# A change to a kernel

A Trainium2 kernel in Tile. Each change is traced through the code before it is run; then its result is given, and at the end why.

## The inputs

From the reference program:

~~~python
D_MODEL = 1024
BATCH = 1
SEQ = 512
DEPTH = 1
N_META = 16
D_SSD = D_MODEL
D_CONF = D_MODEL
D_MIX = D_SSD + D_CONF
SSD_HEADDIM = 64
SSD_HEADS = D_SSD // SSD_HEADDIM
SSD_GROUPS = 4
SSD_HPG = SSD_HEADS // SSD_GROUPS
SSD_STATE = 128
SSD_CONV = 4
SSD_CHUNK = 128
D_XBC = D_SSD + 2 * SSD_GROUPS * SSD_STATE
CONF_KERNEL = 31
D_IN = D_SSD + D_XBC + SSD_HEADS + 2 * D_CONF
PEER_HEADS = 8
PEER_NKEYS = 128
PEER_EXPERTS = PEER_NKEYS * PEER_NKEYS
PEER_DKEY = 256
PEER_TOPK = 16
PEER_BLOCK = 256
EPS = 1e-5
HEAD_DIM = 64
N_Q_HEADS = 8
N_KV_HEADS = 2
Q_REP = N_Q_HEADS // N_KV_HEADS
ATTN_WIDTH = N_Q_HEADS * HEAD_DIM
KV_WIDTH = N_KV_HEADS * HEAD_DIM
WINDOW = 128
ATTN_BLOCK = 128
N_GMLP_GROUPS = 8
GMLP_WIDTH = D_MODEL - ATTN_WIDTH
GMLP_GROUP_DIM = GMLP_WIDTH // N_GMLP_GROUPS
CHUNK = 128
MIX_WIDTH = ATTN_WIDTH + GMLP_WIDTH
IN_WIDTH = ATTN_WIDTH + 2 * KV_WIDTH + 2 * GMLP_WIDTH
N_EXPERTS = 32
TOP_K = 4
D_FF = D_MODEL
SWIGLU_LIMIT = 7.0
SWIGLU_ALPHA = 1.702
def setup_inputs(seed=0):
    out = dict(first_inputs(seed))
    for name, value in second_inputs(seed + 1).items():
        if name != "x":
            out[name + "_2"] = value
    return out
def setup_inputs(seed=0):
    import zlib
    import numpy as np
    out = dict(_drawn_inputs(seed))
    spreads = {}
    factors = {'ssd_conv_b': 2.778,
     'ssd_D': 10.657,
     'conf_conv_b': 3.146,
     'conf_ln_g': 2.779,
     'conf_ln_b': 5.152,
     'b_in_2': 3.62,
     'sinks_2': 49.815,
     'ln_v_g_2': 6.527,
     'ln_v_b_2': 24.121,
     'b_spatial_2': 4.153,
     'b_router_2': 4.347,
     'b_gate_2': 8.0,
     'b_up_2': 8.0,
     'b_down_2': 6.364,
     'ln2_b_2': 2.852,
     'ssd_norm_w': 2.751,
     'norm_ffn_w': 2.884,
     'b_out_2': 2.699}
    for name, (base, spread) in spreads.items():
        noise = np.random.default_rng([zlib.crc32(name.encode()), seed]).standard_normal(out[name].shape)
        drawn = base * np.exp(spread * noise) if base else spread * noise
        out[name] = __import__('jax').numpy.asarray(drawn.astype(out[name].dtype))
    for name, factor in factors.items():
        out[name] = (out[name] * factor).astype(out[name].dtype)
    return out
~~~

## The kernel

This version passes the check below. Parts that the changes do not touch are left out, as marked.

~~~python
from contextlib import ExitStack
import numpy as np
import concourse.bass as bass
import concourse.tile as tile
from concourse import mybir
F32 = mybir.dt.float32
F32R = mybir.dt.float32r
BF = mybir.dt.bfloat16
I32 = mybir.dt.int32
U32 = mybir.dt.uint32
AF = mybir.ActivationFunctionType
OP = mybir.AluOpType
# ... lines 13 to 30 left out
def layout(i):
# ... lines 32 to 37 left out
    for j in range(8):
        cols.append(np.arange(3088 + 128 * j, 3088 + 128 * (j + 1)))
        cols.append(np.arange(4112 + 128 * j, 4112 + 128 * (j + 1)))
    cols.append(np.arange(2048, 3072))
    cols.append(np.arange(1024, 2048))
# ... lines 43 to 69 left out
    for n in ("gate", "up", "down"):
# ... lines 71 to 73 left out
                              f["b_out_2"][0], f["ln1_g_2"][0], f["ln1_b_2"][0], f["ln2_g_2"][0],
                              f["ln2_b_2"][0]])[None]
    o["w_q"] = f["peer_w_query"][0].reshape(8, 128, 16, 128).transpose(2, 1, 0, 3).reshape(16, 128, 1024)
    sk = np.stack([f["peer_sub_keys_1"][0], f["peer_sub_keys_2"][0]], axis=1)
    o["sk"] = sk.transpose(3, 0, 1, 2).reshape(128, 2048)
    o["w_dn"] = f["peer_w_down"][0]
# ... lines 80 to 88 stand in the diff
YEND = 128 * NBIG + 64 * (32 - NBIG)
A_R = (5.3, 5.1, 5.3)
A_NP = 5
A_F = (0, 2, 2, 2, 1, 1, 2, 2, 1, 1, 1, 1, 1, 1, 2, 2)
class K:
    def __init__(self, tc, A):
        self.tc = tc
        self.nc = tc.nc
        self.A = A
    def pool(self, st, name, bufs=1, space=None, side=None):
# ... lines 99 to 101 left out
        return st.enter_context(self.tc.tile_pool(name=name, bufs=bufs, **kw))
    def bank(self, name="ps"):
        return self.ps.tile([128, 512], F32, name=name, tag="ps")
    def mm3(self, ps, a, b, start, stop):
        nc = self.nc
        nc.tensor.matmul(ps, a[0], b[0], start=start, stop=False)
        nc.tensor.matmul(ps, a[0], b[1], start=False, stop=False)
        nc.tensor.matmul(ps, a[1], b[0], start=False, stop=stop)
    def setup(self, st):
        self.cp = self.pool(st, "cp")
        self.sm = self.pool(st, "sm")
        self.ps = self.pool(st, "ps", bufs=8, space=bass.MemoryType.PSUM)
# ... lines 114 to 119 left out
        self.smap = dp.tile([64, 128, 2 * NT], F32, name="smap")
        self.consts()
    def consts(self):
# ... lines 123 to 127 left out
        nc.gpsimd.affine_select(self.ident, ones, pattern=[[-1, 128]], compare_op=OP.is_equal, fill=0.0,
# ... lines 129 to 134 left out
        self.identb = c.tile([128, 128], BF, name="identb")
        nc.vector.tensor_copy(self.identb, self.ident)
        self.negb = c.tile([128, 128], BF, name="negb")
# ... lines 138 to 148 left out
    def rstd(self, *args, **kw):
        for _ in self.rstd_steps(*args, **kw):
            pass
    def rstd_steps(self, out, ss, scale, pool=None):
# ... lines 153 to 158 left out
        nc.vector.tensor_scalar(v, ss, scale, EPS, op0=OP.mult, op1=OP.add)
# ... lines 160 to 163 left out
        for _ in range(3):
# ... lines 165 to 175 left out
    def phase_a(self):
        nc, tc, A, h = self.nc, self.tc, self.A, self.h
# ... lines 178 to 188 left out
        CW = {0: tuple(w0.tile([128, 8, 256], F32R, name=n, bufs=1) for n in ("cw0h", "cw0l"))}
# ... lines 190 to 199 left out
        W, HL = {}, {}
        def wload(i):
            if i < 42:
                W[i] = ip.tile([128, 1024], F32, name="wf", bufs=3)
                if i >= 40:
                    k0 = 8 + 4 * (i - 40)
                    nc.sync.dma_start(W[i].rearrange("p (k f) -> p k f", k=4), A["w_o"][:, k0:k0 + 4, :256])
                elif 16 <= i < 24:
                    n, kk = divmod(i - 16, 4)
                    nc.sync.dma_start(W[i].rearrange("p (k f) -> p k f", k=2),
                                      A["w_z"][:, 2 * kk:2 * kk + 2, n * 512:(n + 1) * 512])
                else:
                    nc.sync.dma_start(W[i], A["w_ch"][i if i < 16 else i - 8])
        def wsplit(i):
            if i < 40:
                HL[i] = self.split(ip, W.pop(i), [128, 1024], "w", bufs=3, lo_eng=nc.gpsimd)
            elif i < 42:
                ks = slice(4 * (i - 40), 4 * (i - 39))
                w = W.pop(i).rearrange("p (k f) -> p k f", k=4)
                nc.scalar.copy(CW[0][0][:, ks], w)
                nc.gpsimd.tensor_sub(CW[0][1][:, ks], w, CW[0][0][:, ks])
        with ExitStack() as s2:
# ... lines 222 to 234 left out
            for t in (1, 2, 0, 3, 4):
                _, o, n = SP5[t]
# ... lines 237 to 239 left out
                for q in range(2):
# ... lines 241 to 245 left out
                    nc.scalar.copy(ut[:, 4 * q:4 * q + 4, o:o + n], p4)
# ... lines 247 to 254 left out
            nc.scalar.copy(rs[:, :272], p[0][:, :272])
            nc.vector.tensor_copy(rs[:, 272:], p[1][:, :256])
            for k in range(8):
                u = pp.tile([128, 528], F32, name="u", bufs=2)
                nc.vector.scalar_tensor_tensor(u, ut[:, k], self.c("nmw", k), rs, op0=OP.mult, op1=OP.mult)
                nc.scalar.copy(uh[:, k], u)
                (nc.vector if k % 3 == 1 else nc.gpsimd).tensor_tensor(ul[:, k], u, uh[:, k], op=OP.subtract)
            nc.scalar.copy(wdh, wdt)
# ... lines 263 to 265 left out
        HALF = (slice(0, 272), slice(272, 528))
        NP = A_NP
        dve, pool, done, summed = [], [], set(), []
# ... lines 269 to 280 left out
        def tap():
            while dve:
                g = dve.pop(0)
# ... lines 284 to 296 left out
        def offload(n):
            while n and pool:
                c = next(pool[0], None)
                if c is None:
                    pool.pop(0)
                elif c:
# ... lines 303 to 306 left out
        def decays():
# ... lines 308 to 311 left out
            elif scal is not None and scal not in dve:
                scal = None
                cum = self.ssd_cumsum(dta)
        def chunk(i):
            hi, lo = HL.pop(i)
            ps = (self.bank("pa")[:, :272], self.bank("pb")[:, :256])
            for k in range(8):
                ks = slice(k * 128, (k + 1) * 128)
                for q in range(2):
                    self.mm3(ps[q], (hi[:, ks], lo[:, ks]), (uh[:, k, HALF[q]], ul[:, k, HALF[q]]), k == 0, k == 7)
            return ps
        def conf(j, pa, pg):
            glu = glus[j % 5]
            sg = gp.tile([128, 528], F32, name="sg", bufs=4)
            for q in range(2):
                nc.scalar.activation(sg[:, HALF[q]], pg[q], AF.Sigmoid)
# ... lines 328 to 341 left out
            def on_pool():
                a2 = gp.tile([128, 512], F32, name="acc2", bufs=1)
                for q in range(31 - NP, 31):
                    tm = a2 if q == 31 - NP else gp.tile([128, 528], F32, name="sg", bufs=4)[:, :512]
                    nc.scalar.activation(tm, glu[:, 16 + q:528 + q], AF.Copy, scale=self.cv[:, o + q:o + q + 1])
# ... lines 347 to 357 left out
                summed.append(j)
                yield 1
            dve.append(on_dve())
            pool.append(on_pool())
        def xconv(j, pc):
            pre = pres[j % 2]
            jj = j + 8 if j < 8 else j - 8
            acc = gp.tile([128, 528], F32, name="acc", bufs=2)
            o = CV["scw"][0] + 4 * jj
            for q in range(2):
                nc.scalar.copy(pre[:, 3 + HALF[q].start:3 + HALF[q].stop], pc[q])
            nc.scalar.activation(acc, pre[:, :528], AF.Identity, bias=self.c("scb", jj), scale=self.cv[:, o:o + 1])
# ... lines 370 to 373 left out
            return lambda: nc.scalar.activation(xbc[:, jj, :], acc, AF.Silu)
# ... lines 375 to 394 left out
        for n in range(2):
            pz = [self.bank("pz") for _ in range(4)]
            for kk in range(4):
# ... lines 398 to 401 left out
                hi, lo = HL.pop(i)
                for k2 in range(2):
                    k = 2 * kk + k2
                    ks = slice(k2 * 512, (k2 + 1) * 512)
                    for t in range(4):
                        ts = slice(16 + t * 128, 144 + t * 128)
# ... lines 408 to 496 left out
        XT, BT, CB, XD, XW, LL, SS, Y = {}, {}, {}, {}, {}, {}, {}, {}
        def trans(c):
            _, o, n = SP5[c]
# ... lines 500 to 532 left out
        def state(c):
            n = SP5[c][2]
            Sn = SS[c + 1] = sp.tile([128, 1024], F32, name="S", bufs=2)
            S = SS.get(c)
# ... lines 537 to 549 left out
        def ymm(c, g):
            _, o, n = SP5[c]
            L = LL.pop((c, g))
            if g == 0:
                Y[c] = sp.tile([128, 1024], F32, name="y", bufs=1)
                nc.gpsimd.tensor_mul(v3(Y[c]), v3(XT[c]), self.r("dsk")[:, :, None].to_broadcast([128, 16, 64]))
            y = Y[c]
            py = self.bank("py")
            for q in range(4):
                hs = slice((4 * g + q) * 64, (4 * g + q + 1) * 64)
# ... lines 560 to 562 left out
            gs = slice(g * 256, (g + 1) * 256)
            yo = sp.tile([128, 256], F32, name="yo", bufs=2)
            nc.vector.tensor_mul(v3(yo), v3(py[:, 256:]), ea[:, c, 4 * g:4 * g + 4][:, :, None].to_broadcast([128, 4, 64]))
            nc.vector.tensor_add(yo, yo, py[:, :256])
# ... lines 567 to 569 left out
        def gnorm(c):
            y = Y[c]
# ... lines 572 to 586 left out
        for _ in norm:
# ... lines 588 to 593 left out
        def csplit(t):
            ts = slice(t * 128, (t + 1) * 128)
            nc.scalar.copy(clh[:, :, ts], cvo[:, :, ts])
            (nc.gpsimd if t % 2 else nc.vector).tensor_tensor(cll[:, :, ts], cvo[:, :, ts], clh[:, :, ts], op=OP.subtract)
# ... lines 598 to 603 left out
        at = [0]
        def cload(i):
            if i < 28 and i not in CF:
                q, kk = 1 + i // 4, i % 4
                half, n = divmod(q, 4)
                k0 = 2 * kk if half else 8 + 2 * kk
                CF[i] = wr.tile([128, 2, 256], F32, name="cwf", bufs=3)
                nc.sync.dma_start(CF[i], A["w_o"][:, k0:k0 + 2, n * 256:(n + 1) * 256])
        def csteps(n):
            while at[0] < min(n, 28):
# ... lines 614 to 621 left out
                hi, lo = CW[q]
                ks = slice(2 * kk, 2 * kk + 2)
                cload(i)
                w = CF.pop(i)
                nc.scalar.copy(hi[:, ks], w)
                nc.gpsimd.tensor_tensor(lo[:, ks], w, hi[:, ks], op=OP.subtract)
# ... lines 628 to 633 left out
        NG, cap = [0], [24]
        def group(q, t):
            hi, lo = CW[q]
            lh, ll = (clh, cll) if q < 4 else LH
            ts = slice(t * 128, (t + 1) * 128)
            p = self.bank("po")[:, :256]
            for k in range(8):
                self.mm3(p, (lh[:, k, ts], ll[:, k, ts]), (hi[:, k], lo[:, k]), k == 0, k == 7)
            hs = h[:, t, q % 4 * 256:(q % 4 + 1) * 256]
            nc.vector.tensor_add(hs, hs, p)
            NG[0] += 1
            csteps(min(NG[0] + 3, cap[0]))
# ... lines 646 to 670 left out
        def lhs(t):
# ... lines 672 to 674 left out
            for q in range(2):
# ... lines 676 to 682 left out
                ks = slice(4 * q, 4 * q + 4)
                nc.scalar.copy(lh[:, ks], f3(x))
                nc.gpsimd.tensor_sub(ll[:, ks], f3(x), lh[:, ks])
        n = 0
        for c in range(1, 5):
            if c < 4:
                state(c)
            for g in range(4):
# ... lines 691 to 697 left out
                for _ in range(A_F[n]):
# ... lines 699 to 704 left out
        for _ in fill:
# ... lines 706 to 709 left out
        for _ in fill:
# ... lines 711 to 790 left out
    def topk(self, bpool, pool, v, ix, idx, gate, pairs=None):
# ... lines 792 to 794 left out
        B4 = [128, 8, 16, 16]
        v_4 = lambda a: a.rearrange("p (h a b) -> p h a b", h=8, a=16)
        cand = big()
        nc.vector.tensor_tensor(v_4(cand), v4[:, :, 0, :][:, :, :, None].to_broadcast(B4),
                                v4[:, :, 1, :][:, :, None, :].to_broadcast(B4), op=OP.add)
# ... lines 800 to 815 left out
        for q in range(2):
            oh = v_4(big())
            nc.vector.tensor_tensor(oh, abf[:, q][:, :, :, None].to_broadcast(B4),
                                    self.io128[:, None, None, :16].to_broadcast(B4), op=OP.is_equal)
            yield 2.2
            nc.vector.tensor_mul(oh, oh, ix4[:, :, q, :][:, :, None, :].to_broadcast(B4))
            yield 2.2
            nc.vector.tensor_reduce(e2[:, q], oh, axis=AX.X, op=OP.add)
# ... lines 824 to 839 left out
    def gate_map(self, pool, t, e2, gate):
        nc = self.nc
        pT = pool.tile([128, 3, 128], F32, name="gmT", bufs=1)
# ... lines 843 to 845 left out
        nc.scalar.copy(pT, p[:, :384].rearrange("p (q t) -> p q t", q=3))
        yield 0.0
        pend = None
        def flush(last):
            stage, q, b, oh = pend
            p = self.bank("pgm")
            for w in range(4):
                nc.tensor.matmul(p[:, w * 128:(w + 1) * 128], oh[:, 1, w], oh[:, 0, w], start=True, stop=True)
            nc.scalar.copy(stage[:, :, 4 * q:4 * q + 4].rearrange("p i t -> p t i"),
                           p.rearrange("p (t i) -> p t i", t=4))
            if q == 3:
                nc.scalar.dma_start(self.gmap[(t - NG) * 8 + b], stage.rearrange("p i t -> p (i t)"))
        for b in range(8):
            stage = pool.tile([128, 128, 16], F32, name="gst", bufs=2)
            for q in range(4):
                oh = pool.tile([128, 2, 4, 128], F32, name="oh", bufs=2)
                t0 = b * 16 + q * 4
# ... lines 863 to 871 stand in the diff
        flush(True)
    def gather_tiles(self, tiles, up):
        nc, A = self.nc, self.A
# ... lines 875 to 893 stand in the diff
                                             in_offset=bass.IndirectOffsetOnAxis(ap=todo[issued][1], axis=0))
                bufs.append(u)
                issued += 1
            us = [bufs.pop(0) for _ in range(w)]
            done += w
            t, xn, _, _, gate = tiles[i]
            if c == "d":
                if j == 0:
                    act[i] = self.a_pool.tile([128, 128], F32, name="act", bufs=2)
                nc.vector.scalar_tensor_tensor(us[0], us[0], 1.0, xn, op0=OP.mult, op1=OP.mult,
                                               accum_out=act[i][:, j:j + 1])
                if j == 127:
                    nc.scalar.activation(act[i], act[i], AF.Gelu)
                    yield 0.0
                    nc.vector.tensor_mul(act[i], act[i], gate.rearrange("p h k -> p (h k)"))
                    p = self.bank("pgt")
                    nc.tensor.transpose(p[:, :128], act[i], self.ident)
                    aT[i] = self.a_pool.tile([128, 128], F32, name="aT", bufs=2)
# ... lines 912 to 939 stand in the diff
        credit = {}
        def take(gen, budget):
            credit[gen] = credit.get(gen, 0.0) + budget
            while credit[gen] > 0:
                c = next(gen, None)
                if c is None:
# ... lines 946 to 951 left out
        with ExitStack() as st:
            st.enter_context(self.tc.manual_schedule())
            bp = self.pool(st, "bp")
            self.xst = ExitStack()
            xp = self.pool(self.xst, "xp", side="right")
            xh = self.xh = xp.tile([128, 8, 512], F32R, name="xh")
            xl = self.xl = xp.tile([128, 8, 512], F32R, name="xl")
            gup = self.gup = self.pool(self.xst, "gup", side="right")
            xg = [bp.tile([128, 1024], F32, name=f"xn{t}") for t in range(NG)]
            idx = [[bp.tile([128, 128], I32, name=f"idx{t}{q}") for q in range(2)] for t in range(NG)]
            e2 = [None] * NG + [bp.tile([128, 2, 8, 16], F32, name=f"pr{t}") for t in range(NG, 4)]
# ... lines 963 to 976 stand in the diff
                if i < len(seq):
# ... lines 978 to 986 stand in the diff
                at[0] += 1
                wload(i + 3)
                wsplit(i + 2)
                return HL.pop(i)
            s1 = ExitStack()
            sp = self.pool(s1, "b1")
# ... lines 993 to 998 stand in the diff
                qx = self.pool(s2, "qx")
                qp = self.pool(s2, "qp")
                for j in range(3):
                    wload(j)
                fw = self.row(qp, "fw")
                sk = qp.tile([128, 2048], F32, name="sk")
# ... lines 1005 to 1008 left out
                xn = xg + [qx.tile([128, 1024], F32, name="xn", bufs=2) for t in range(3 - NG)]
                def tsplit(t, q):
                    ts = slice(t * 128, (t + 1) * 128)
                    self.transpose_split(xh[:, :, ts], xl[:, :, ts], xn[t], (q,))
# ... lines 1013 to 1015 left out
                def query(j, half):
                    if j not in PQ:
                        PQ[j] = self.bank("pq")
                    hi, lo = HL[j]
                    c = slice(half * 256, half * 256 + 256)
                    for k in range(8):
                        ks = slice(k * 128, (k + 1) * 128)
                        self.mm3(PQ[j][:, c], (hi[:, ks], lo[:, ks]), (xh[:, k, c], xl[:, k, c]), k == 0, k == 7)
                def sumsq(t):
                    sq = xn[t] if t < 3 else qp.tile([128, 1024], F32, name="junk")
                    nc.scalar.activation(sq, h[:, t], AF.Square, accum_out=ss[:, t:t + 1])
                for t in range(3):
                    sumsq(t)
# ... lines 1029 to 1031 left out
                tsplit(0, 0)
                tsplit(0, 1)
                sumsq(3)
                steps = self.rstd_steps(ss[:, 2:], ss[:, 2:], 1.0 / 1024)
                for q in range(2):
                    tsplit(1, q)
                    for _ in range(5):
                        next(steps, None)
                for _ in steps:
# ... lines 1041 to 1043 left out
                xn.append(qx.tile([128, 1024], F32, name="xn", bufs=2))
                norm(3)
                for t in range(2, 4):
                    for q in range(2):
                        tsplit(t, q)
# ... lines 1049 to 1052 left out
                def first16(j):
# ... lines 1054 to 1056 left out
                    qT = QT.pop(j)
# ... lines 1058 to 1061 left out
                    nc.scalar.copy(sc, p)
                    for t in range(4):
                        self.top16(qp, sc[:, t * 128:(t + 1) * 128], tv1[t][:, j], ti1[t][:, j], 128)
                for j in range(16):
                    hi, lo = weights()
                    p = PQ.pop(j, None)
                    if p is None:
                        p = self.bank("pq")
                        for k in range(8):
                            ks = slice(k * 128, (k + 1) * 128)
                            self.mm3(p, (hi[:, ks], lo[:, ks]), (xh[:, k], xl[:, k]), k == 0, k == 7)
                    QT[j] = qp.tile([128, 512], F32, name="qT", bufs=3)
                    nc.scalar.copy(QT[j], p)
# ... lines 1075 to 1079 left out
            self.a_pool = bp
            up = None
            gat = self.gather_tiles([(t, xg[t], idx[t][0], idx[t][1], gate[t]) for t in range(NG)], lambda: up)
            side = chain(*[self.topk(rp, rp, tv1[t], ti1[t], idx[t], gate[t]) for t in range(NG)],
                         *[self.topk(rp, rp, tv1[t], ti1[t], None, gate[t], e2[t]) for t in range(NG, 4)],
                         *[self.gate_map(rp, t, e2[t], gate[t]) for t in range(NG, 4)])
            GT, ST, AA = {}, {}, {}
            v3 = lambda x: x.rearrange("p (b t) -> p b t", t=16)
            def load_g(j):
# ... lines 1089 to 1107 stand in the diff
                for k in range(8):
                    ks = slice(k * 128, (k + 1) * 128)
# ... lines 1110 to 1118 stand in the diff
                    stage = tp.tile([128, 2, NT], F32, name="sst", bufs=2)
                score(stage[:, b % 2])
                if b % 2:
                    nc.scalar.dma_start(self.smap[b // 2], stage.rearrange("p b t -> p (b t)"))
                if up is None and take(side, 3.3 if b < 12 else SR):
                    sr.close()
                    up = self.pool(sr, "up", side="right")
                if up is not None and FUSE // 8 not in GT and b > FUSE - 8:
                    load_g(FUSE // 8)
                if b >= 12:
                    take(gat, GR)
            py = self.py = [self.bank("py") for _ in range(2 * ND)]
            for b in range(FUSE, 128):
                if b % 8 == 2:
                    load_g((b // 8 + 1) % 16)
                ST[b] = tp.tile([128, 2, NT], F32, name="sst", bufs=2)[:, 0]
                score(ST[b])
                act(b)
                if b > FUSE:
# ... lines 1138 to 1145 stand in the diff
            for t in range(ND):
                up_mm(w, 127, t)
            s1.close()
            self.lw = self.row(xp, "lw")
            self.cs = self.sm.tile([128, 4], F32, name="c_ss")
# ... lines 1151 to 1158 stand in the diff
                    up_mm(w, b, t)
                take(gat, GR2)
# ... lines 1161 to 1185 stand in the diff
        nc, A = self.nc, self.A
        if i > 16:
            return
        w = self.CW[i] = self.gup.tile([128, 1024], F32, name="gu", bufs=GB)
        if 8 <= i < 13:
            nc.sync.dma_start(w, A["w_qk"][(4, 0, 1, 2, 3)[i - 8]])
        else:
            n, q = divmod(i if i < 8 else i - 5, 4)
            nc.sync.dma_start(w[:, :768].rearrange("p (k f) -> p k f", k=2),
                              A["w_vug"][:, 2 * q:2 * q + 2, n * 384:(n + 1) * 384])
    def cw_split(self, i, dst=None):
# ... lines 1197 to 1200 left out
        hi, lo = dst or (self.gup.tile([128, 1024], F32R, name="gu", bufs=GB) for _ in range(2))
        w = self.CW.pop(i)
        nc.scalar.copy(hi[:, :n], w[:, :n])
        nc.gpsimd.tensor_sub(lo[:, :n], w[:, :n], hi[:, :n])
        self.CHL[i] = hi, lo
    def weave(self, t, *other):
        s = self.cs[:, t:t + 1]
        steps = self.rstd_steps(s, s, 1.0 / 1024)
        for f, a in other:
            for n in range(2):
                next(steps, None)
                next(steps, None)
                f(a, n)
        for _ in steps:
            pass
        h = self.h[:, t]
        self.nc.vector.scalar_tensor_tensor(h, h, s, self.lw, op0=OP.mult, op1=OP.mult)
    def sumsq(self, t, junk):
        self.nc.scalar.activation(junk, self.h[:, t], AF.Square, accum_out=self.cs[:, t:t + 1])
    def tsplit(self, t, q):
        ts = slice(t * 128, (t + 1) * 128)
        self.transpose_split(self.xh[:, :, ts], self.xl[:, :, ts], self.h[:, t], (q,))
    def add_up(self, t, n):
        hs = self.h[:, t, n * 512:(n + 1) * 512]
        self.nc.vector.tensor_add(hs, hs, self.py[2 * (t - NG) + n])
    def split(self, pool, src, shape, tag, bufs=2, hi_eng=None, lo_eng=None):
        nc = self.nc
        hi = pool.tile(shape, F32R, name=tag + "h", bufs=bufs)
        lo = pool.tile(shape, F32R, name=tag + "l", bufs=bufs)
        nc.scalar.copy(hi, src)
        (lo_eng or nc.vector).tensor_tensor(lo, src, hi, op=OP.subtract)
        return hi, lo
    def transpose_split(self, hi, lo, src, parts=(0, 1)):
        nc = self.nc
        for q in parts:
# ... lines 1236 to 1240 left out
            sl = (slice(None), slice(4 * q, 4 * q + 4))
            nc.scalar.copy(hi[sl], p4)
            nc.vector.tensor_sub(lo[sl], p4, hi[sl])
    def ln_tail(self, pool, out, r, s, g, b, junk, b_eng=None):
# ... lines 1245 to 1251 left out
        nc.scalar.activation(junk, r, AF.Square, bias=nm, accum_out=rs)
        for q in range(2):
            c = slice(q * 512, (q + 1) * 512)
            nc.vector.scalar_tensor_tensor(out[:, c], r[:, c], nm, g[:, c], op0=OP.add, op1=OP.mult)
        self.rstd(rs, rs, 1.0 / 1024)
        for q in range(2):
            c = slice(q * 512, (q + 1) * 512)
            nc.vector.scalar_tensor_tensor(out[:, c], out[:, c], rs, b[:, c], op0=OP.mult, op1=OP.add)
    def phase_c(self):
        nc, A, h = self.nc, self.A, self.h
# ... lines 1262 to 1271 left out
        WO = [tuple(wo[0].tile([128, 8, 512], F32R, name=n) for n in ("c_oh0", "c_ol0"))]
# ... lines 1273 to 1275 left out
        wload, wsplit, HL = self.cw_load, self.cw_split, self.CHL
        bvug = self.row(ip, "bvug")
        sm_t = lambda: cp.tile([128, 8, 256], F32, name="c_sm", bufs=2)
        self.weave(2, (self.tsplit, 1), (self.add_up, 3))
        wsplit(3, [a.rearrange("p k f -> p (k f)") for a in WO[0]])
        self.sumsq(3, sm_t().rearrange("p a b -> p (a b)")[:, :1024])
        def vug(n):
            pv = [self.bank("pv")[:, :384] for _ in range(4)]
            def mm(q, i, t):
                hi, lo = HL[i]
                ts = slice(t * 128, (t + 1) * 128)
                for k2 in range(2):
                    k = 2 * q + k2
                    ks = slice(k2 * 384, (k2 + 1) * 384)
                    self.mm3(pv[t], (xh[:, k, ts], xl[:, k, ts]), (hi[:, ks], lo[:, ks]), k == 0, k == 7)
            if n == 0:
                for t in range(4):
                    for q in range(4):
                        mm(q, q, t)
                    if t == 0:
                        self.weave(3, (self.tsplit, 2))
                    if t == 1:
                        self.tsplit(3, 0)
                        self.tsplit(3, 1)
                    if t < 2:
                        wload(4 + t)
            else:
                for q in range(4):
# ... lines 1304 to 1308 left out
                    del HL[i]
                    yield
            for t in range(4):
                for dst, c0, c1 in ((g, 0, 512), (u, 512, 1024), (v, 1024, 1152)):
                    a, b = max(c0, n * 384), min(c1, (n + 1) * 384)
                    if a < b:
                        nc.vector.tensor_add(dst[:, t, a - c0:b - c0], pv[t][:, a - n * 384:b - n * 384], bvug[:, a:b])
        def qk(j):
# ... lines 1317 to 1319 left out
            hi, lo = HL.pop(i)
            p = self.bank("pq")
            for k in range(8):
                ks = slice(k * 128, (k + 1) * 128)
                self.mm3(p, (hi[:, ks], lo[:, ks]), (xh[:, k], xl[:, k]), k == 0, k == 7)
            nc.scalar.activation(qT[:, j], p, AF.Identity, bias=bq[:, j:j + 1], scale=1.0 if j == 4 else 0.125)
        def wout(n, k):
            w = cp.tile([128, 512], F32, name="c_of", bufs=4)
            nc.sync.dma_start(w, A["w_o2"][:, k, n * 512:(n + 1) * 512])
            nc.scalar.copy(WO[n][0][:, k], w)
# ... lines 1330 to 1337 left out
        for _ in vug(0):
# ... lines 1339 to 1343 left out
        for i in range(4):
            del HL[i]
# ... lines 1346 to 1352 left out
        for _ in vug(1):
# ... lines 1354 to 1385 left out
        def attn_s(t):
            ts = slice(t * 128, (t + 1) * 128)
            k0 = 128 if t == 0 else 0
            ks = slice((t - 1) * 128 + k0, (t + 1) * 128)
            mx = MX[t] = cp.tile([128, 4, 8], F32, name="c_mx", bufs=2)
            PP = {}
            for j0 in (0, 2):
                for q in range(2):
                    PP[j0, q] = self.bank("psc").rearrange("p (j k) -> p j k", j=2)
                for j in range(2):
                    for q in range(2):
                        qs = slice(q * 64, (q + 1) * 64)
                        p = PP[j0, q][:, j]
                        nc.tensor.matmul(p[:, k0:], qT[qs, j0 + j, ts], qT[qs, 4, ks], start=True, stop=False)
# ... lines 1400 to 1427 left out
        def attn_b(t):
            mh, ml = mix[t] = tuple(rp.tile([128, 8, 128], F32R, name=n, bufs=2) for n in ("c_mh", "c_ml"))
            sm = SM.pop(t)
# ... lines 1431 to 1433 left out
            PT = {}
            def tr(i):
                j0, q = grp[i]
                pt = self.bank("ptp").rearrange("p (j b k) -> p j b k", j=2, b=2)
                pT = PT[i] = cp.tile([128, 2, 2, 128], F32, name="c_pT", bufs=2)
# ... lines 1439 to 1441 left out
                nc.scalar.copy(pT[:, :, b0:], pt[:, :, b0:])
            def pv(i):
                j0, q = grp[i]
                pT = PT.pop(i)
                for j in range(2):
                    for b in range(b0, 2):
                        nc.tensor.matmul(po[q * 64:(q + 1) * 64, (j0 + j) * 128:(j0 + j + 1) * 128],
                                         v[:, t - 1 + b, q * 64:(q + 1) * 64], pT[:, j, b],
# ... lines 1450 to 1456 left out
            nc.scalar.copy(mh[:, :4], p4)
            nc.vector.tensor_sub(ml[:, :4], p4, mh[:, :4])
        SG = {}
        def sgu_a(t):
            g3 = lambda a: a.rearrange("p (g d) -> p g d", d=64)
            p = self.bank("pg")
# ... lines 1463 to 1468 left out
        def sgu_b(t):
            mh, ml = mix[t]
            sq = SG.pop(t)
# ... lines 1472 to 1475 left out
            nc.scalar.copy(mh[:, 4:], p4)
            nc.vector.tensor_sub(ml[:, 4:], p4, mh[:, 4:])
        R = {}
        def outp(t, n):
# ... lines 1480 to 1483 left out
            ns = slice(n * 512, (n + 1) * 512)
# ... lines 1485 to 1489 left out
        def ln(t):
            r, s = R.pop(t)
            junk = rp.tile([128, 1024], BF, name="c_junk", bufs=1)
# ... lines 1493 to 1516 left out
        WO.append(tuple(op.tile([128, 8, 512], F32R, name=n) for n in ("c_oh1", "c_ol1")))
# ... lines 1518 to 1593 left out
    def open_weights(self):
# ... lines 1595 to 1603 left out
        seq = []
# ... lines 1605 to 1663 left out
    def route_init(self, st):
# ... lines 1665 to 1676 left out
        self.oh = c.tile([128, 4, 32], F32, name="oh_e")
# ... lines 1678 to 1699 left out
    def route(self, cp, t):
        nc = self.nc
        hT = []
        for q in range(2):
            pt = self.bank("pt")
            hT.append(cp.tile([128, 4, 128], F32, name="r_hT", bufs=2))
# ... lines 1706 to 1732 left out
        slot = cp.tile([128, 32], F32, name="r_slot", bufs=2)
# ... lines 1734 to 1757 left out
    def rank_experts(self, mp, selr, selg, selu):
        nc, pos, cnt = self.nc, self.pos, self.cnt
        scr = mp.tile([128, 1024], F32, name="m_hid", bufs=1)
        T = scr.rearrange("p (e f) -> p e f", f=32)
        B3 = [128, 32, 32]
# ... lines 1763 to 1780 left out
    def dispatch(self, mp):
        nc, pos, cnt = self.nc, self.pos, self.cnt
        a, b, c0, c2 = self.cv, self.zero, self.em[0], self.em[2]
        cap, nov, ovb, base = (b[:, 32 * q:32 * q + 32] for q in range(4))
        eq, d1, d2, tmp = (c2[:, 32 * q:32 * q + 32] for q in range(4))
        own = c0[:, 112:128].rearrange("p (c e) -> p c e", e=4)
        sg = a[:, 0:128].rearrange("p (c e) -> p c e", e=32)
        B3, B4 = [128, 32, 32], [128, 4, 32]
        nc.vector.tensor_scalar(eq, pos, 2.0, None, op0=OP.is_equal)
        nc.vector.tensor_scalar(cap, pos, float(NBIG), -64.0, op0=OP.is_ge, op1=OP.mult)
        nc.vector.scalar_tensor_tensor(cap, eq, float(XCAP), cap, op0=OP.mult, op1=OP.add)
# ... lines 1792 to 1799 left out
        T = scr.rearrange("p (e f) -> p e f", f=32)
        io = self.io32
# ... lines 1802 to 1808 left out
        U, W = T[:1], self.em[1][:1]
# ... lines 1810 to 1813 left out
        I = scr2.rearrange("p (e f) -> p e f", f=32)[:1]
# ... lines 1815 to 1820 left out
        nc.vector.tensor_tensor(U, U, I, op=OP.mult)
# ... lines 1822 to 1825 left out
        nc.vector.tensor_reduce(V, I, axis=AX.X, op=OP.add)
# ... lines 1827 to 1884 left out
        ps = []
# ... lines 1886 to 1890 left out
    def combine(self, ps, parts, t, s):
# ... lines 1892 to 1895 left out
        for n in range(2):
            ns = slice(n * 512, (n + 1) * 512)
# ... lines 1898 to 1902 left out
    def last_stat(self, t, s, o):
        nc = self.nc
        hs = self.h[:, t]
        nc.scalar.activation(o, hs, AF.Square, bias=s[:, 0:1], accum_out=s[:, 1:2])
# ... lines 1907 to 1909 left out
        nc.scalar.activation(o, hs, AF.Identity, bias=s[:, 0:1], scale=s[:, 1:2])
    def last_tile(self, out, t, s, o, w, g, b):
        nc = self.nc
        hs = self.h[:, t]
        nc.scalar.activation(o, hs, AF.Square, bias=s[:, 0:1], accum_out=s[:, 1:2])
# ... lines 1915 to 1932 left out
        nc.vector.tensor_scalar(pg, pg, 7.0, None, op0=OP.min)
        nc.scalar.activation(sg, pg, AF.Sigmoid, scale=1.702)
        nc.vector.tensor_scalar(out, pu, 7.0, -7.0, op0=OP.min, op1=OP.max)
        nc.vector.scalar_tensor_tensor(out, out, 1.0, pg, op0=OP.add, op1=OP.mult)
        nc.vector.tensor_mul(out, out, sg)
    def phase_d(self, out):
        nc, A, h, tc = self.nc, self.A, self.h, self.tc
        with ExitStack() as st:
# ... lines 1941 to 1947 left out
            P = {"gate": 0, "up": 64, "down": 0}
# ... lines 1949 to 1952 left out
            S = {}
# ... lines 1954 to 2004 left out
            def mm(ps, x, wh, wl, q, last):
                for k2 in range(2):
                    k = 2 * q + k2
                    for n in range(2):
                        ns = slice(n * 512, (n + 1) * 512)
# ... lines 2010 to 2060 left out
            def rest():
# ... lines 2062 to 2083 left out
            def bank(name):
                tb.append(tb.pop(0))
                return tb[-1]
# ... lines 2087 to 2096 left out
            for i in range(N):
# ... lines 2098 to 2105 left out
                def up(mid):
                    U = gemm(x, "up", i, mid)
# ... lines 2108 to 2177 left out
    def overflow(self, mp, xs, gather, mm, s, out):
        nc, A, tc = self.nc, self.A, self.tc
        ds = bass.ds
        n = nc.values_load(self.nblk[0:1, 0:1], min_val=0, max_val=32)
        with tc.For_i(0, n, 1) as i:
# ... lines 2183 to 2188 left out
            def biased(m, x):
# ... lines 2190 to 2201 left out
                for n in range(2):
                    ns = slice(n * 512, (n + 1) * 512)
# ... lines 2204 to 2208 left out
            for n in range(2):
                ns = slice(n * 512, (n + 1) * 512)
# ... lines 2211 to 2243 left out
    A = {n: nc.dram_tensor(f"in_{n}_dram", a.shape, mybir.dt.from_np(a.dtype), kind="ExternalInput").ap()
         for n, a in arrays.items()}
# ... lines 2246 to 2250 left out
~~~

## The check

Each version is built for the chip and then run in the instruction-level simulator with its race detector on. The run must end, and the outputs must be finite and agree with the reference within bounds. A version can fail by a data race, a semaphore race, a deadlock, NaN or inf, wrong values, a read of memory that it has not written, or a refusal by the build. The simulator fills memory that was never written with NaN and refuses most reads of bytes that still belong to an earlier tile. Tile gives a tile its slot at its first write; tiles of one tag take their slots in the order in which the code first writes them, while other ready work may be reordered; a deadlock over slots is found when the kernel is built. The race detector takes semaphore waits and drains, with what follows from them, as order. Queue order serves between TensorE's matmuls and transposes, except in the row-tile case below; on another engine it does not order a compute instruction's write after an earlier compute instruction's read, whatever the distance. It also counts as data races, when nothing orders them, two engines on one PSUM bank and 32-partition quadrant, reads included; two matmuls from different row tiles of one tiling mode into one bank and quadrant; and two Pool instructions in which different Q7 cores both read or both write the same 16 partitions, the cores being counted from each operand's start partition. A wait on an engine's compute instruction covers its earlier compute instructions. Most reads of SBUF or PSUM bytes last written under another tensor's name are refused, padding included.

## Change 1, to the kernel above

~~~diff
--- before.py
+++ after.py
@@ -80,9 +80,9 @@
     o["w_dT"] = f["peer_w_down"][0].reshape(128, 128, 8, 128).transpose(0, 3, 2, 1).reshape(128, 128, 1024)
     o["w_up"] = f["peer_w_up"][0]
     return {k: np.ascontiguousarray(v) for k, v in o.items()}
-SR, GR, GR2 = 3.6, 0.9, 4.2
-FUSE, GF = 72, 2.8
-NG, GB = 2, 8
+SR, GR, GR2 = 4.0, 0.8, 1.4
+FUSE, GF = 88, 2.0
+NG, GB = 1, 8
 ND = 4 - NG
 NT = 128 * ND
 D0, NBIG, XCAP, WAHEAD = 2, 16, 64, 3
@@ -863,9 +863,8 @@
                 B4 = [128, 2, 4, 128]
                 nc.vector.tensor_tensor(oh, self.io128[:, None, None, :].to_broadcast(B4),
                                         pT[:, :2, t0:t0 + 4][:, :, :, None].to_broadcast(B4), op=OP.is_equal)
-                for w in range(4):
-                    nc.scalar.activation(oh[:, 0, w], oh[:, 0, w], AF.Identity, scale=pT[:, 2, t0 + w:t0 + w + 1])
-                yield 1.45
+                nc.vector.tensor_mul(oh[:, 0], oh[:, 0], pT[:, 2, t0:t0 + 4][:, :, None].to_broadcast([128, 4, 128]))
+                yield 1.9
                 if pend is not None:
                     flush(False)
                 pend = (stage, q, b, oh)
@@ -875,19 +874,20 @@
         n = len(tiles)
         seq = [("d", 0, s) for s in range(128)]
         for i in range(n):
-            for j in range(32):
+            for j in range(64):
                 seq.append(("u", i, j))
-                seq += [("d", i + 1, s) for s in range(4 * j, 4 * j + 4)] if i + 1 < n else []
+                seq += [("d", i + 1, s) for s in range(2 * j, 2 * j + 2)] if i + 1 < n else []
         todo = []
         for c, i, j in seq:
             if c == "d":
                 todo.append((A["w_dn"], tiles[i][2][:, j:j + 1]))
             else:
-                todo += [(A["w_up"], tiles[i][3][:, 32 * g + j:32 * g + j + 1]) for g in range(4)]
-        bufs, act, aT, P = [], {}, {}, {}
+                js = [j // 32 * 64 + j % 32 + 32 * g for g in range(2)]
+                todo += [(A["w_up"], tiles[i][3][:, q:q + 1]) for q in js]
+        bufs, act, aT = [], {}, {}
         done = issued = 0
         for c, i, j in seq:
-            w = 1 if c == "d" else 4
+            w = 1 if c == "d" else 2
             while issued < min(len(todo), done + GB - 1):
                 u = self.gup.tile([128, 1024], F32, name="gu", bufs=GB)
                 nc.gpsimd.indirect_dma_start(out=u, out_offset=None, in_=todo[issued][0],
@@ -912,28 +912,29 @@
                     nc.scalar.copy(aT[i], p[:, :128])
             else:
                 up_pool = up()
-                if j == 0:
-                    if i == 0:
-                        self.eq = up_pool.tile([128, 32, 32], F32, name="eq")
-                        io = self.io128[:, :32]
-                        B3 = [128, 32, 32]
-                        nc.vector.tensor_tensor(self.eq, io[:, None, :].to_broadcast(B3),
-                                                io[:, :, None].to_broadcast(B3), op=OP.is_equal)
-                    P[i] = [self.bank("pg") for _ in range(2)]
-                if j % 8 == 0:
-                    M = up_pool.tile([128, 4, 8, 32], F32, name="am", bufs=2)
-                    B4 = [128, 4, 8, 32]
-                    a4 = aT[i].rearrange("p (g j) -> p g j", j=32)[:, :, j:j + 8]
+                half, jj = divmod(j, 32)
+                if jj == 0:
+                    P = self.bank("pg")
+                if jj % 8 == 0:
+                    M = up_pool.tile([128, 2, 8, 32], F32, name="am", bufs=1)
+                    B4 = [128, 2, 8, 32]
+                    a4 = aT[i].rearrange("p (h g j) -> p h g j", h=2, j=32)[:, half, :, jj:jj + 8]
                     nc.vector.tensor_tensor(M, a4[:, :, :, None].to_broadcast(B4),
-                                            self.eq[:, j:j + 8][:, None].to_broadcast(B4), op=OP.mult)
-                for q in range(2):
-                    for g in range(4):
-                        nc.tensor.matmul(P[i][q][32 * g:32 * g + 32], M[:, g, j % 8],
-                                         us[g][:, q * 512:(q + 1) * 512], start=(j == 0), stop=(j == 31))
-                if j == 31:
+                                            self.eq[:, jj:jj + 8][:, None].to_broadcast(B4), op=OP.mult)
+                for g in range(2):
                     for q in range(2):
-                        hs = self.h[:, t, q * 512:(q + 1) * 512]
-                        nc.vector.tensor_add(hs, hs, P[i][q])
+                        c0 = 64 * g + 32 * q
+                        nc.tensor.matmul(P[c0:c0 + 32], M[:, g, jj % 8], us[g][:, q * 512:(q + 1) * 512],
+                                         start=(jj == 0), stop=(jj == 31))
+                if jj == 31:
+                    r = slice(64 * half, 64 * half + 64)
+                    for q in range(2):
+                        Y = up_pool.tile([128, 512], F32, name="gy", bufs=1)
+                        for g in range(2):
+                            r0 = 64 * half + 32 * g
+                            nc.scalar.copy(Y[r0:r0 + 32], P[64 * g + 32 * q:64 * g + 32 * q + 32])
+                        hs = self.h[r, t, q * 512:(q + 1) * 512]
+                        nc.vector.tensor_add(hs, hs, Y[r])
             yield 1.0 * w
     def phase_b(self):
         nc, A, h = self.nc, self.A, self.h
@@ -963,14 +964,10 @@
             gate = [bp.tile([128, 8, 16], F32, name=f"gate{t}") for t in range(4)]
             W, HL = {}, {}
             seq = [A["w_q"][j] for j in range(16)] + [A["w_dT"][b] for b in range(FUSE)]
-            plain = set()
             ups = [A["w_up"][b * 128:(b + 1) * 128] for b in range(128)]
             for b in range(FUSE, 129):
                 seq += [A["w_dT"][b]] if b < 128 else []
-                if b > FUSE:
-                    plain.add(len(seq))
-                    seq.append(ups[b - 1])
-            plain.update(range(len(seq), len(seq) + FUSE))
+                seq += [ups[b - 1]] if b > FUSE else []
             seq += ups[:FUSE]
             at = [0]
             def wload(i):
@@ -978,9 +975,7 @@
                     W[i] = bp.tile([128, 1024], F32, name="wf", bufs=4)
                     nc.sync.dma_start(W[i], seq[i])
             def wsplit(i):
-                if i in plain:
-                    HL[i] = W.pop(i)
-                elif i < len(seq):
+                if i < len(seq):
                     HL[i] = self.split(bp, W.pop(i), [128, 1024], "ws", bufs=3, lo_eng=nc.gpsimd)
             def weights():
                 i = at[0]
@@ -993,6 +988,9 @@
             self.io128 = sp.tile([128, 128], F32, name="io128")
             nc.gpsimd.iota(self.io128, pattern=[[1, 128]], base=0, channel_multiplier=0,
                            allow_small_or_imprecise_dtypes=True)
+            self.eq = bp.tile([128, 32, 32], BF, name="eq")
+            io, B3 = self.io128[:, :32], [128, 32, 32]
+            nc.vector.tensor_tensor(self.eq, io[:, None, :].to_broadcast(B3), io[:, :, None].to_broadcast(B3), op=OP.is_equal)
             tv1 = [sp.tile([128, 16, 16], F32, name=f"tv1_{t}") for t in range(4)]
             ti1 = [sp.tile([128, 16, 16], U32, name=f"ti1_{t}") for t in range(4)]
             with ExitStack() as s2:
@@ -1089,19 +1087,18 @@
                 GT[j] = up.tile([128, 8 * ND, 128], F32, name="G", bufs=2)
                 nc.sync.dma_start(GT[j], self.gmap[:, :, j * 128:j * 128 + 128].rearrange("b p f -> p b f"))
             def load_s(j):
-                if j < FUSE // 4:
-                    S = up.tile([128, 2, 2, NT], F32, name="S", bufs=3)
-                    for q in range(4):
-                        ST[4 * j + q] = S[:, q // 2, q % 2]
-                    nc.sync.dma_start(S.rearrange("p b c t -> p b (c t)"),
-                                      self.smap[2 * j:2 * j + 2].rearrange("b p f -> p b f"))
+                if j < FUSE // 2:
+                    S = up.tile([128, 2, NT], F32, name="S", bufs=3)
+                    for q in range(2):
+                        ST[2 * j + q] = S[:, q]
+                    nc.sync.dma_start(S.rearrange("p b t -> p (b t)"), self.smap[j])
             def ua(b):
-                a = up.tile([128, NT], F32, name="ua", bufs=4)
+                a = up.tile([128, NT], F32, name="ua", bufs=2)
                 j = b % 8
                 nc.vector.tensor_mul(v3(a), v3(ST.pop(b)), GT[b // 8][:, :, j * 16:(j + 1) * 16])
                 return a
             def act(b):
-                AA[b] = ua(b)
+                AA[b] = self.split(up, ua(b), [128, NT], "ua", bufs=3)
             def score(dst):
                 hi, lo = weights()
                 p = self.bank("pS")[:, :NT]
@@ -1110,9 +1107,11 @@
                     self.mm3(p, (hi[:, ks], lo[:, ks]), (xh[:, k, 128 * NG:], xl[:, k, 128 * NG:]), k == 0, k == 7)
                 nc.scalar.activation(dst, p, AF.Gelu)
             def up_mm(w, b, t):
-                a = AA[b][:, t * 128:(t + 1) * 128]
+                (hi, lo), (ah, al) = w, AA[b]
+                ts = slice(t * 128, (t + 1) * 128)
                 for n in range(2):
-                    nc.tensor.matmul(py[2 * t + n], a, w[:, n * 512:(n + 1) * 512], start=(b == FUSE), stop=(b == FUSE - 1))
+                    ns = slice(n * 512, (n + 1) * 512)
+                    self.mm3(py[2 * t + n], (ah[:, ts], al[:, ts]), (hi[:, ns], lo[:, ns]), b == FUSE, b == FUSE - 1)
             stage = None
             for b in range(FUSE):
                 if b % 2 == 0:
@@ -1138,8 +1137,8 @@
                     w = weights()
                     for t in range(ND):
                         up_mm(w, b - 1, t)
-                if b in (118, 122, 126):
-                    load_s((b - 118) // 4)
+                if b in (122, 124, 126):
+                    load_s((b - 122) // 2)
                 take(gat, GF)
             act(0)
             w = weights()
@@ -1151,8 +1150,8 @@
             for b in range(FUSE - 3):
                 if b % 8 == 2 and b // 8 + 1 < FUSE // 8:
                     load_g(b // 8 + 1)
-                if b % 4 == 0 and b:
-                    load_s(b // 4 + 2)
+                if b % 2 == 0 and b:
+                    load_s(b // 2 + 2)
                 w = weights()
                 act(b + 1)
                 for t in range(ND):
@@ -1161,25 +1160,27 @@
             lw = [weights() for _ in range(3)]
             take(gat, 1e9)
             junk = lambda: up.tile([128, 8 * ND, 128], F32, name="G", bufs=2).rearrange("p a b -> p (a b)")[:, :1024]
-            for b in (FUSE - 2, FUSE - 1):
-                act(b)
+            rest = [(b, ua(b)) for b in (FUSE - 2, FUSE - 1)]
+            for b, a in rest:
+                AA[b] = self.split(up, a, [128, NT], "ua", bufs=3)
             self.sumsq(0, junk())
-            self.sumsq(1, junk())
             def last(t):
                 for q in range(3):
                     up_mm(lw[q], FUSE - 3 + q, t)
             self.CW, self.CHL = {}, {}
             for i in range(4):
                 self.cw_load(i)
+            self.weave(0)
             last(0)
-            self.weave(0)
             self.cw_split(0)
-            self.add_up(2, 0)
-            self.add_up(2, 1)
-            self.sumsq(2, junk())
-            self.weave(1, (self.tsplit, 0))
+            self.add_up(1, 0)
+            self.add_up(1, 1)
+            self.sumsq(1, junk())
             self.cw_split(1)
             last(1)
+            self.weave(1, (self.add_up, 2), (self.tsplit, 0))
+            last(2)
+            self.sumsq(2, junk())
             self.cw_split(2)
             sr.close()
     def cw_load(self, i):
~~~

### Trace

1. The hunks in diff order.
   - Constants: NG 2→1, so ND=3 and NT=384; FUSE=88; SR, GR, GR2, GF retuned.
   - `gate_map`: four ScalarE scalings become one `tensor_mul`; its yield goes 1.45→1.9.
   - `gather_tiles`: 64 up-steps of 2 tokens; one PSUM bank `P` per half; `am` one buffer; new tag `gy`; `eq` moves to `bp` as BF.
   - `plain` removed: every weight is split into `wsh`/`wsl`.
   - `load_s`: S is [128,2,384], one smap row each. `ua` has bufs 2, and `act` splits into `uah`/`ual` with bufs 3.
   - `up_mm` uses `mm3`. The tail order of `weave`, `last`, `add_up` and `sumsq` changes.

2. PSUM count. `py` is `2 * ND` = 6 tiles of tag `ps`, bufs=8. Could a fused trip need more than two others? `score` takes one `pS`, freed by its Gelu. `P` takes one bank per half. `pgt` is copied to `aT` before `P` is first written. Total 6+1+1=8. At jj==0 of half 1, the old `P` has been read by four ScalarE copies issued earlier, so its slot returns without needing anything later. `pgm` belongs to `side`, which ends before `py` is first written. Eight suffices.

3. Gather indexing. For j=0: half 0, jj 0, tokens [0,32]. For j=33: half 1, jj 1, tokens 65 and 97. For j=63: tokens 95 and 127. `a4` splits the token as 64h+32g+j, the same formula. `M[:, g, jj % 8]` has its only nonzero column at jj, so row jj of `P[64g+32q..]` gets that token's sum while all other rows get zeros added. The 128 tokens are each covered once.

4. Zero regions inside `P`. Four groups are open in one bank, at c0 = 0, 64, 32, 96, each with its own `start=(jj == 0)`. Does one start clear another's bits? The Trainium skill's PSUM page says the zero region is the bank times the written 32-partition quadrants, so groups in different quadrants are independent. K is 128 in all four, so there is one row tile and only the column tile changes. No conflict.

5. Evacuation. `nc.scalar.copy(Y[r0:r0 + 32], P[...])` moves a 32-partition block between quadrant starts; for half=1, g=0, q=1 it is P[32:64] to Y[64:96]. The Trainium skill does not state a ban on differing input and output start quadrants; each access starts at a multiple of 32. `tensor_add(hs, hs, Y[r])` reads 64 partitions at 0 or 64; both g blocks have been written under that Y, and both SBUF inputs start in one quadrant, so the VectorE hang clause does not arise. The unwritten half of Y is not read.

6. `eq`. It is written right after `io128`, lives in `bp`, and outlives `s1.close()`. Values 0 and 1 are exact in bf16, and the product goes to fp32 `M`. `am` bufs=1: the next M waits for the earlier eight steps' matmuls, which need nothing from it.

7. Is `up` open by the first trip at FUSE? `side` is paid 12·3.3+76·4.0=343.6. Three gate maps cost at least 3·32·1.9=182.4, leaving 161.2 for four topk runs. The passing code paid 255.6 against 2·46.4=92.8, so it only proves topk ≤ 162.8 or so. The full topk yields are in left-out lines; the printed ones are 2.2 each, four for the two loops. The bounds nearly meet, and the last trip may overshoot, so an overrun is improbable but not excluded.

8. Gather pace. `d` takes 128 units: 76·0.8=60.8, then 40·2.0=80, so it ends near b=121, well after `up` opens. The rest fits 85·1.4 plus `take(gat, 1e9)`. At most 7 unused `gu` tiles are issued ahead with 8 slots, and each up-step consumes 2.

9. Weight order. `seq` after FUSE is w_dT[88], w_dT[89], ups[88], and so on, ending with ups[127] and then ups[0..87]; the fused loop calls `weights()` in that order. Three HL pairs are live at i, i+1, i+2 with bufs=3. At the end `lw` holds the last three, and the split of the last reuses the pair of ups[84], whose matmuls precede it.

10. S and AA. `load_s` 0,1,2 come at b=122,124,126. At b=2 j=3 reuses S0, whose ST[0] and ST[1] are consumed by `act(0)` and `act(1)`. At b=82 j=43 is the last (ST 86, 87); at b=84 j=44 is skipped. AA: after b=84, AA[85], AA[86], AA[87] occupy the three slots and AA[84]'s matmuls are already issued. `rest` holds two `ua` tiles with bufs 2. G: 88/8=11 is whole; GT[11] is loaded late in the first loop, b=90 loads 12, b=122 loads 0, b=74 loads 10.

11. Query phase. `xn` now has three `qx` tiles on two slots. The third replaces xn[1], whose `tsplit(1, q)` calls precede the append in the code; `sumsq` for t<3 finds its tile. No later printed read of xn[1] exists.

12. Tail. `last(0)` fills py[0], py[1], and `add_up(1, n)` reads 2·(1−1)+n. `last(1)` precedes `weave(1, (add_up, 2), ...)`, which reads py[2], py[3]. `last(2)` fills py[4], py[5] for phase C's `(add_up, 3)`. `tsplit(0)` follows `weave(0)`, and h tile 0 is complete after the gather. `mm3` passes start only to its first product at b=88 and stop at b=87.

13. Space. `up` goes from about 44 to 49 KiB, `sst` gains 2 KiB and `bp` loses about 2 KiB. Growth is near 5 KiB and the full total cannot be formed from printed lines.

14. Weighing. Nothing certain was found. The residual risks are the space and the topk budget of step 7. The riskiest access is the four-quadrant accumulation in one bank, closed by the per-quadrant zero region; the forecast is a pass.

Verdict before the run: it passes the check (chance of passing: 79 in 100).

### Result

The version passed the check. It also gave the right result on a Trainium2 chip.

## Why change 1 passed

A near version deadlocked:

~~~text
DeadlockException: Deadlock detected!
Tile pS_13024 (needed by I-13025, InstMatmult from kernel.py::107) is waiting for a slot of tag 'ps' of pool 'ps' (bufs=8); all of that tag's slots are held by pg_13003, pg_13004, py_10526, py_10527, py_10528, py_10529, py_10530, py_10531.
Tile wf_13170 (needed by I-13171, InstDMACopy from kernel.py::968) is waiting for a slot of tag 'wf' (without tag= or offset=, a tile's tag is its name) of pool 'bp' (bufs=4); all of that tag's slots are held by wf_13018, wf_13056, wf_13083, wf_13121.
If the tiles on a line above must be live at the same time, raise bufs= for their tag or give some of them another tag.
[cut]
~~~

From that version to this one:

~~~diff
--- before.py
+++ after.py
@@ -875,7 +875,7 @@
         seq = [("d", 0, s) for s in range(128)]
         for i in range(n):
-            for j in range(32):
+            for j in range(64):
                 seq.append(("u", i, j))
-                seq += [("d", i + 1, s) for s in range(4 * j, 4 * j + 4)] if i + 1 < n else []
+                seq += [("d", i + 1, s) for s in range(2 * j, 2 * j + 2)] if i + 1 < n else []
         todo = []
         for c, i, j in seq:
@@ -883,9 +883,10 @@
                 todo.append((A["w_dn"], tiles[i][2][:, j:j + 1]))
             else:
-                todo += [(A["w_up"], tiles[i][3][:, 32 * g + j:32 * g + j + 1]) for g in range(4)]
-        bufs, act, aT, P = [], {}, {}, {}
+                js = [j // 32 * 64 + j % 32 + 32 * g for g in range(2)]
+                todo += [(A["w_up"], tiles[i][3][:, q:q + 1]) for q in js]
+        bufs, act, aT = [], {}, {}
         done = issued = 0
         for c, i, j in seq:
-            w = 1 if c == "d" else 4
+            w = 1 if c == "d" else 2
             while issued < min(len(todo), done + GB - 1):
                 u = self.gup.tile([128, 1024], F32, name="gu", bufs=GB)
@@ -912,20 +913,27 @@
             else:
                 up_pool = up()
-                if j == 0:
-                    P[i] = [self.bank("pg") for _ in range(2)]
-                if j % 4 == 0:
-                    M = up_pool.tile([128, 4, 4, 32], F32, name="am", bufs=2)
-                    B4 = [128, 4, 4, 32]
-                    a4 = aT[i].rearrange("p (g j) -> p g j", j=32)[:, :, j:j + 4]
+                half, jj = divmod(j, 32)
+                if jj == 0:
+                    P = self.bank("pg")
+                if jj % 8 == 0:
+                    M = up_pool.tile([128, 2, 8, 32], F32, name="am", bufs=1)
+                    B4 = [128, 2, 8, 32]
+                    a4 = aT[i].rearrange("p (h g j) -> p h g j", h=2, j=32)[:, half, :, jj:jj + 8]
                     nc.vector.tensor_tensor(M, a4[:, :, :, None].to_broadcast(B4),
-                                            self.eq[:, j:j + 4][:, None].to_broadcast(B4), op=OP.mult)
-                for q in range(2):
-                    for g in range(4):
-                        nc.tensor.matmul(P[i][q][32 * g:32 * g + 32], M[:, g, j % 4],
-                                         us[g][:, q * 512:(q + 1) * 512], start=(j == 0), stop=(j == 31))
-                if j == 31:
+                                            self.eq[:, jj:jj + 8][:, None].to_broadcast(B4), op=OP.mult)
+                for g in range(2):
                     for q in range(2):
-                        hs = self.h[:, t, q * 512:(q + 1) * 512]
-                        nc.vector.tensor_add(hs, hs, P[i][q])
+                        c0 = 64 * g + 32 * q
+                        nc.tensor.matmul(P[c0:c0 + 32], M[:, g, jj % 8], us[g][:, q * 512:(q + 1) * 512],
+                                         start=(jj == 0), stop=(jj == 31))
+                if jj == 31:
+                    r = slice(64 * half, 64 * half + 64)
+                    for q in range(2):
+                        Y = up_pool.tile([128, 512], F32, name="gy", bufs=1)
+                        for g in range(2):
+                            r0 = 64 * half + 32 * g
+                            nc.scalar.copy(Y[r0:r0 + 32], P[64 * g + 32 * q:64 * g + 32 * q + 32])
+                        hs = self.h[r, t, q * 512:(q + 1) * 512]
+                        nc.vector.tensor_add(hs, hs, Y[r])
             yield 1.0 * w
     def phase_b(self):
~~~

The tightest place is PSUM: tag `ps` has `bufs=8`, and with `NG` 1 `py = self.py = [self.bank("py") for _ in range(2 * ND)]` takes 2·3 = 6 slots for the rest of the phase. The fused loop also needs one `pS` per `score`, and the gather's up-steps start inside that loop, so they may hold one slot.

`P = self.bank("pg")` under `if jj == 0` holds exactly one, with the two column halves and two groups in its four quadrants. Then 6+1+1 = 8. At `jj == 31` the ScalarE copies empty it before the second half asks for a bank.

The near version wrote `P[i] = [self.bank("pg") for _ in range(2)]` and released them only after `j == 31`, with calls of `score` in between. Its message shows that sum: six `py` and two `pg` hold all eight slots, and `pS_13024` waits. The `pg` slots could be freed only by the `tensor_add` reads at `j == 31`, which come later in code, after the remaining up-step matmuls. The `wf_13170` wait is likely a consequence, as the splits behind it stop.

Before the change `ND` was 2: 4+2+1 = 7. The slot count is code plus message. That four groups may share one bank is a rule of the Trainium skill's PSUM page: a start clears only the bank × quadrants written.

The trace in hindsight. Step 2 decided it: 6+1+1 = 8, which is the count the near version's message shows exceeded, 6+2 with `pS` left over. 

Step 14 names the four-quadrant accumulation as the riskiest access; the tightest margin was the slot count of step 2, with none spare.

Step 7 rested on left-out `topk` yields, and its bound came from a run with two `idx` and two pairs calls, now one and three. The result settles that `up` opens in time. It also settles the space of step 13, whose 44 to 49 KiB recounts correctly, and the ScalarE copies between different quadrants in step 5, which also gave the right result on the chip.

To carry over. When a change raises the number of long-lived accumulator banks, count every tile of that tag live between an accumulation's first and last matmul, including the banks that other code woven in between must still obtain.
